# A change to a kernel

A Trainium2 kernel in raw Bass. Each change is traced through the code before it is run; then its result is given, and at the end why.

## The inputs

From the reference program:

~~~python
D_MODEL = 1024
BATCH = 1
SEQ = 512
DEPTH = 2
EPS = 1e-6
D_FF = 2816
RET_HEADS = 4
RET_DK = 128
RET_DV = 256
RET_QK = RET_HEADS * RET_DK
RET_V = RET_HEADS * RET_DV
RET_CHUNK = 128
ROPE_BASE = 10000.0
DIL_CONFIGS = ((128, 1), (512, 4), (2048, 16))
DIL_HEADS_PER_GROUP = 4
DIL_HEADS = DIL_HEADS_PER_GROUP * len(DIL_CONFIGS)
DIL_DH = 128
DIL_WIDTH = DIL_HEADS * DIL_DH
DIL_OUT = DIL_HEADS_PER_GROUP * DIL_DH
N_BUCKETS = 32
MAX_DISTANCE = 1024
NEG = -1e30
IN_SIZES = (RET_QK, RET_QK, RET_V, RET_V, DIL_WIDTH, DIL_WIDTH, DIL_WIDTH, D_MODEL, D_MODEL)
IN_WIDTH = sum(IN_SIZES)
IN_SPLITS = tuple(int(s) for s in np.cumsum(IN_SIZES)[:-1])
kernel_name = "hybrid_retention_dilated_macaron_encoder"
_drawn_inputs = setup_inputs
def setup_inputs(seed: int = 0) -> dict:
    key = jax.random.key(seed)
    ks = jax.random.split(key, 24)
    f32 = jnp.float32
    nrm = lambda k, shape, fan_in: jax.random.normal(k, shape, f32) * (fan_in ** -0.5)
    gain = lambda k, shape: 1.0 + 0.02 * jax.random.normal(k, shape, f32)
    decay_exp = (5.0 + jnp.arange(RET_HEADS, dtype=f32))[None, None, :] + \
        0.25 * jax.random.uniform(ks[9], (DEPTH, 2, RET_HEADS), f32)
    return {
        "x": jax.random.normal(ks[0], (BATCH, SEQ, D_MODEL), f32),
        "rel_bias": 0.2 * jax.random.normal(ks[1], (N_BUCKETS, DIL_HEADS), f32),
        "norm_ffn1": gain(ks[2], (DEPTH, D_MODEL)),
        "ffn1_gate": nrm(ks[3], (DEPTH, D_MODEL, D_FF), D_MODEL),
        "ffn1_up": nrm(ks[4], (DEPTH, D_MODEL, D_FF), D_MODEL),
        "ffn1_down": nrm(ks[5], (DEPTH, D_FF, D_MODEL), D_FF),
        "norm_mix": gain(ks[6], (DEPTH, D_MODEL)),
        "w_in": nrm(ks[7], (DEPTH, D_MODEL, IN_WIDTH), D_MODEL),
        "b_gate": 0.02 * jax.random.normal(ks[8], (DEPTH, 2 * D_MODEL), f32),
        "ret_decay_exp": decay_exp,
        "ret_norm": gain(ks[10], (DEPTH, RET_V)),
        "w_ret_o": nrm(ks[11], (DEPTH, RET_V, D_MODEL), RET_V),
        "dil_q_norm": gain(ks[12], (DEPTH, DIL_DH)),
        "dil_k_norm": gain(ks[13], (DEPTH, DIL_DH)),
        "w_dil_o": nrm(ks[14], (DEPTH, DIL_OUT, D_MODEL), DIL_OUT),
        "w_out": nrm(ks[15], (DEPTH, D_MODEL, D_MODEL), D_MODEL),
        "norm_ffn2": gain(ks[16], (DEPTH, D_MODEL)),
        "ffn2_gate": nrm(ks[17], (DEPTH, D_MODEL, D_FF), D_MODEL),
        "ffn2_up": nrm(ks[18], (DEPTH, D_MODEL, D_FF), D_MODEL),
        "ffn2_down": nrm(ks[19], (DEPTH, D_FF, D_MODEL), D_FF),
    }
def setup_inputs(seed=0):
    import zlib
    import numpy as np
    out = dict(_drawn_inputs(seed))
    spreads = {}
    factors = {'rel_bias': 3.463,
     'norm_ffn1': 3.932,
     'norm_mix': 2.862,
     'b_gate': 8.0,
     'ret_norm': 6.281,
     'dil_q_norm': 8.0,
     'dil_k_norm': 8.0,
     'norm_ffn2': 5.128}
    for name, (base, spread) in spreads.items():
        noise = np.random.default_rng([zlib.crc32(name.encode()), seed]).standard_normal(out[name].shape)
        drawn = base * np.exp(spread * noise) if base else spread * noise
        out[name] = __import__('jax').numpy.asarray(drawn.astype(out[name].dtype))
    for name, factor in factors.items():
        out[name] = (out[name] * factor).astype(out[name].dtype)
    return out
~~~

## The kernel

This version passes the check below. Parts that the changes do not touch are left out, as marked.

~~~python
import math
from typing import NamedTuple
import numpy as np
import concourse.bass as bass
from concourse import mybir
from contextlib import ExitStack
P = 128
SEQ, D_MODEL, DEPTH, D_FF = 512, 1024, 2, 2816
RET_HEADS, RET_DK, RET_DV = 4, 128, 256
DIL_GROUPS, DIL_HPG, DIL_DH = 3, 4, 128
N_BUCKETS, MAX_DISTANCE, EPS, NEG = 32, 1024, 1e-6, -1e30
KT = D_MODEL // P
NB = SEQ // P
C_RQ, C_RK, C_RV, C_RG = 0, 512, 1024, 2048
C_DQ, C_DK, C_DV, C_GR, C_GD = 3072, 4608, 6144, 7680, 8704
# ... lines 16 to 18 left out
NC, NT, WD = 2 * NB - 1, 2 * NB + 1, 2 * P
R_N = (0, 8, 16)
R_BG, R_RN, R_QN, R_KN, ROWS = 24, 40, 48, 49, 50
class Unit(NamedTuple):
    index: object
    slot: int
    turn: object
# ... lines 26 to 44 stand in the diff
          c_ident, c_cos, c_sin, c_onehot, c_dist, c_sel, out):
    fp32, f32r = mybir.dt.float32, mybir.dt.float32r
    ALU, ACT, AX = mybir.AluOpType, mybir.ActivationFunctionType, mybir.AxisListType
    ds = bass.ds
    x_spill = nc.dram_tensor("x_spill", [P, KT, SEQ], fp32, kind="Internal").ap()
    bias_diag = nc.dram_tensor("bias_diag", [DIL_GROUPS * DIL_HPG, NT * WD], fp32, kind="Internal")
# ... lines 51 to 54 left out
    win_v, reto_v, dilo_v, wout_v = (w.rearrange(rows, p=P) for w in (w_in, w_ret_o, w_dil_o, w_out))
# ... lines 56 to 59 left out
    with ctx:
        def sb(name, shape, dt=fp32):
            return ctx.enter_context(nc.sbuf_tensor(name, shape, dt))
        def sem(name):
            return ctx.enter_context(nc.semaphore(name))
        raw = sb("raw", [P, 2, 2048])
        w_hi = sb("w_hi", [P, 2, 2048], f32r)
        w_lo = sb("w_lo", [P, 2, 2048], f32r)
        xs = sb("xs", [P, KT, SEQ])
        h_hi = sb("h_hi", [P, KT, SEQ], f32r)
        h_lo = sb("h_lo", [P, KT, SEQ], f32r)
# ... lines 71 to 75 left out
        r_b = sb("r_b", [P, SEQ])
# ... lines 77 to 82 left out
        ident = sb("ident", [P, P])
        ones = sb("ones", [P, 2])
        eps_c = sb("eps_c", [P, 1])
        params = sb("params", [P, DEPTH * ROWS])
        par = sb("par", [P, ROWS])
        gq = sb("gq", [P, 1])
        work = sb("work", [P, 16, SEQ])
        flat = work[:, :, :].rearrange("p t n -> p (t n)")
        def tiny(name, n=NB):
            return sb(name, [P, n])
# ... lines 93 to 100 stand in the diff
        dexp = sb("dexp", [8, 2])
        d_e, d_y, d_w, d_ln, d_d, d_s, d_s2, d_p, d_lg, d_m = (
            sb(f"d_{k}", [56, 2]) for k in ("e", "y", "w", "ln", "d", "s", "s2", "p", "lg", "m"))
        PB = [ctx.enter_context(nc.psum_tensor(f"proj{i}", [P, SEQ], fp32)) for i in range(4)]
        AB = [ctx.enter_context(nc.psum_tensor(f"acc{i}", [P, SEQ], fp32)) for i in range(4)]
# ... lines 106 to 114 left out
        silu = work[:, 2:4, :]
        dil_v = work[:, 4:7, :].rearrange("p g (b n) -> p g b n", n=P)
        s_sb = flat[:, 7 * SEQ:7 * SEQ + 768]
# ... lines 118 to 127 stand in the diff
        onehot = xs[0:N_BUCKETS + 1, 0:5, :].rearrange("p t n -> p (t n)")[:, 0:NT * WD]
        bdiag = [work[0:12, t, :] for t in (8, 9, 13, 14, 15)]
        prow = work[0:DEPTH * ROWS, 10, 0:P]
        dist, dneg, dpos = cos_r[0:56, 0:WD], cos_r[0:56, WD:2 * WD], sin_r[0:56, 0:WD]
        ident_in, x_in, ones_set = sem("ident_in"), [sem("x_in0"), sem("x_in1")], sem("ones_set")
        bias_in, decay_in, dist_in, params_in, rope_in = (
            sem(k) for k in ("bias_in", "decay_in", "dist_in", "params_in", "rope_in"))
        relb_one = sem("relb_one")
        params_t, params_ready, dexp_t = sem("params_t"), sem("params_ready"), sem("dexp_t")
        bias_mm, bias_evicted, x_transposed = sem("bias_mm"), sem("bias_evicted"), sem("x_transposed")
# ... lines 138 to 143 stand in the diff
        norm_ln, norm_exp, norm_newton, norm_bcast = (sem(k) for k in ("norm_ln", "norm_exp", "norm_newton", "norm_bcast"))
        r_ready, rope_tables, r6_ready = sem("r_ready"), sem("rope_tables"), sem("r6_ready")
        gate_scaled, sig_ready, gated_ready, up_scaled = (sem(k) for k in ("gate_scaled", "sig_ready", "gated_ready", "up_scaled"))
        hidden_ready, hid_hi, hid_lo, ffn_x = (sem(k) for k in ("hidden_ready", "hid_hi", "hid_lo", "ffn_x"))
        x_spilled, x_restored = sem("x_spilled"), sem("x_restored")
        decay_landed, bias_landed = sem("decay_landed"), sem("bias_landed")
        swapped, rope_step, ret_v_ready, rg_scaled = (sem(k) for k in ("swapped", "rope_step", "ret_v_ready", "rg_scaled"))
        rg_sig, silu_ready, ret_s, ret_p, ret_pv = (sem(k) for k in ("rg_sig", "silu_ready", "ret_s", "ret_p", "ret_pv"))
        ret_o_read, ret_sum, ret_var, ret_ln, ret_exp, ret_newton, ret_bcast = (
            sem(k) for k in ("ret_o_read", "ret_sum", "ret_var", "ret_ln", "ret_exp", "ret_newton", "ret_bcast"))
        ret_sq_added, ret_qk_hi, ret_qk_lo, ret_pt_hi, ret_pt_lo, ret_v_hi_ready, ret_v_lo_ready = (
# ... lines 155 to 164 stand in the diff
            sem(k) for k in ("dil_t", "dil_t_act", "dil_t_dve", "dil_pv", "dil_hi", "dil_lo"))
        mg_scaled, mg_sig, mg_y, mg_sum, mg_hi_ready, mg_lo_ready, mix_x = (
            sem(k) for k in ("mg_scaled", "mg_sig", "mg_y", "mg_sum", "mg_hi_ready", "mg_lo_ready", "mix_x"))
        out_turned, out_copied, stored = sem("out_turned"), sem("out_copied"), sem("stored")
        block = ctx.enter_context(nc.Block())
        @block.sync
        def _(sp):
# ... lines 172 to 175 left out
            def slot(u, n=2048):
                return raw[:, u.slot:u.slot + 1, 0:n]
# ... lines 178 to 180 left out
            def two_cols128(u, w, layer, col0, col1):
                v = slot(u).rearrange("p o (k c) -> p o k c", c=2 * P)
                load(u, [(v[:, :, :, 0:P], w[:, ds(layer, 1), :, ds(col0, P)]),
                         (v[:, :, :, P:2 * P], w[:, ds(layer, 1), :, ds(col1, P)])])
# ... lines 185 to 190 stand in the diff
            def ffn(l, f):
# ... lines 192 to 194 left out
                with sp.Fori(0, PAIRS) as i:
                    for j in (0, 1):
                        at = lambda k: unit(l, base + 2 + 3 * j + k, i, 6, 24)
                        cols256(at(0), gate_v[f], l, (2 * i + j + 1) * GRP)
                        cols256(at(1), up_v[f], l, (2 * i + j + 1) * GRP)
# ... lines 200 to 216 stand in the diff
                two_cols128(u, win_v, l, C_GR + m * P, C_GD + m * P)
# ... lines 218 to 308 left out
        def _(pe):
            def three(o, s_hi, s_lo, m_hi, m_lo, start, stop):
                pe.matmul(o, s_hi, m_hi, start=start, stop=False)
                pe.matmul(o, s_hi, m_lo, start=False, stop=False)
                return pe.matmul(o, s_lo, m_hi, start=False, stop=stop)
            def begin(u):
                pe.wait_ge(weights_lo, u.index + 1 + LO_CREDIT)
            def tile_cols(u, bank, t, fresh=None, width=2 * P, between={}):
                for k in range(KT):
                    for step in between.get(k, ()):
                        step()
                    if fresh is not None:
                        pe.wait_ge(h_lo_ready, 8 * fresh + k + 1 + FREE)
                    c = k * width + t * P
# ... lines 323 to 328 stand in the diff
                    last = three(bank[:, 0:2 * P], h_hi[:, k, t], h_lo[:, k, t],
                                 w_hi[:, u.slot, c:c + 2 * P], w_lo[:, u.slot, c:c + 2 * P], k == 0, k == KT - 1)
                last.then_inc(tiles_done, 1)
            def norm_sums(N):
                pe.wait_ge(ssq_added, (KT - 1) * (N + 1))
                for b in range(NB):
                    last = pe.matmul(AB[0][:, b:b + 1], ssq[:, b * P:(b + 1) * P], ones[:, 0:1], start=True, stop=True)
                last.then_inc(norm_sum, 1)
            def spread(bank, col):
                for b in range(NB):
                    last = pe.matmul(bank[:, b * P:(b + 1) * P], col(b).to_broadcast([P, P]), ident[:, :],
                                     start=True, stop=True)
                return last
# ... lines 342 to 344 left out
            def ffn(l, f):
                base, q0, N = FFN_BASE[f], (2 * l + f) * GROUPS, 3 * l + 2 * f
                def gate(u, q, first=False):
                    begin(u)
                    for t in (0, 1):
                        pe.wait_ge(gate_scaled, 2 * q + t + 1)
                        tile_cols(u, PB[t], t, N if first else None)
                        if first:
                            (norm_sums, norm_spread)[t](N)
# ... lines 354 to 379 left out
                        down(at(2), q, j)
# ... lines 381 to 387 stand in the diff
                t = slice(b * P, (b + 1) * P)
                pe.matmul(AB[0][:, :], xs[:, 0, t], xs[:, 1, :], start=True, stop=True)
                pe.matmul(AB[1][:, 0:P], xs[:, 2, t], xs[:, 3, t], start=True, stop=True)
                pe.matmul(AB[1][:, P:2 * P], xs[:, 4, t], xs[:, 5, t], start=True, stop=True).then_inc(dil_s, 1)
            def dil_turn(H, b):
# ... lines 393 to 397 left out
                for c in (4, 5):
                    last = pe.transpose(AB[1][:, (c - 2) * P:(c - 1) * P], s_sb[:, c * P:(c + 1) * P], ident[:, :])
# ... lines 400 to 407 stand in the diff
                o = AB[3][:, b * P:(b + 1) * P]
                for a in range(NB):
# ... lines 410 to 420 left out
            def ret_values(H, n, a):
# ... lines 422 to 425 left out
                for e in (0, 1):
                    c = (a % 2) * RET_DV + e * P
# ... lines 428 to 455 stand in the diff
                if first is not None:
# ... lines 457 to 467 stand in the diff
                if prev:
# ... lines 469 to 484 left out
                    dil_scores(H - 1, 3)
# ... lines 486 to 554 stand in the diff
                    tile_cols(u, PB[t], t if at is None else at, width=width, between=between)
                def branch(u, M, t, k0, k1, col, between={}):
                    pe.wait_ge(mg_y, 2 * M + t + 1)
                    for k in range(k0, k1):
# ... lines 559 to 561 left out
                        last = three(PB[2 + t][:, :], w_hi[:, u.slot, c:c + P], w_lo[:, u.slot, c:c + P],
# ... lines 563 to 572 left out
                def wout(u, M, half):
                    begin(u)
                    pe.wait_ge(mg_lo_ready, M + 1)
                    for m in range(KT):
                        pe.wait_ge(mix_x, 8 * M + m + 5)
                        c = m * P
# ... lines 579 to 592 stand in the diff
                branch(u, M0, 0, 0, 8, 0, between={3: [turn(1)], 5: [values(1), scores(2)]})
# ... lines 594 to 645 left out
            for half, banks in enumerate((PB, AB)):
                pe.wait_ge(ffn_x, 8 + 8 * GROUPS * 2 * DEPTH - 4 * (1 - half))
                for r in range(NB):
                    for m in range(4):
                        last = pe.transpose(banks[r][:, m * P:(m + 1) * P], xs[:, 4 * half + m, r * P:(r + 1) * P], ident[:, :])
                    last.then_inc(out_turned, 1)
        @block.scalar
# ... lines 653 to 658 stand in the diff
                act.wait_ge(tiles_done, tile + 1 + FIRST_CREDIT)
            def start_norm(N, k, x_ready):
                for m in range(KT):
                    act.wait_ge(*x_ready(m))
                    act.activation(h_hi[:, m, :], xs[:, m, :], ACT.Copy,
                                   scale=par[:, R_N[k] + m:R_N[k] + m + 1]).then_inc(h_hi_ready, 1)
# ... lines 665 to 730 left out
            def scores_hi(H, n, a):
                act.wait_ge(ret_p, 4 * H + a + 1 + FREE)
                if a >= 2:
# ... lines 734 to 758 stand in the diff
                swap_halves(H, 1, T + 1)
# ... lines 760 to 769 left out
                if prev:
                    dil_copy(H - 1, 1)
# ... lines 772 to 778 stand in the diff
                for e in (0, 1):
                    act.wait_ge(rope_step, 6 * H + 6)
                    act.wait_ge(rg_scaled, 2 * H + e + 1)
# ... lines 782 to 831 stand in the diff
                    act.activation(mg_sigm[half][:, t, :], mg_gate[half][:, t, :], ACT.Sigmoid,
                                   bias=par[:, ds(m + R_BG + KT * t, 1)]).then_inc(mg_sig, 1)
                def merged_hi(M, half):
                    act.wait_ge(mg_sum, M + 1)
# ... lines 836 to 841 stand in the diff
                split(unit(l, MERGE_BASE + 2), 1024)
# ... lines 843 to 870 left out
                        blocks(i, j)
# ... lines 872 to 878 stand in the diff
                              x[0][:, c * 512:(c + 1) * 512].rearrange("(i r) d -> i r d", r=NB)).then_inc(x_in[c], 16)
            act.wait_ge(dstep, 1)
            act.activation(d_y[:, :], d_e[:, :], ACT.Exp, scale=-math.log(2.0)).then_inc(d_exp, 1)
# ... lines 882 to 903 left out
        def _(dve):
            def split(u, n=2048):
                dve.wait_ge(weights_hi, u.index + 1)
                dve.tensor_tensor(w_lo[:, u.slot, 0:n], raw[:, u.slot, 0:n], w_hi[:, u.slot, 0:n].bitcast(fp32),
                                  ALU.subtract).then_inc(weights_lo, 1)
            def done(tile):
                dve.wait_ge(tiles_done, tile + 1 + FIRST_CREDIT)
# ... lines 911 to 914 left out
            def newton(y, y0, a, b, var, counter, at):
                dve.scalar_tensor_tensor(a[:, :], y0[:, :], -0.5, y0[:, :], ALU.mult, ALU.mult).then_inc(counter, 1)
                dve.wait_ge(counter, at + 1)
                dve.tensor_tensor(b[:, :], a[:, :], var[:, :], ALU.mult).then_inc(counter, 1)
                dve.wait_ge(counter, at + 2)
                dve.scalar_tensor_tensor(y[:, :], b[:, :], 1.5, y0[:, :], ALU.add, ALU.mult).then_inc(counter, 1)
# ... lines 921 to 1007 left out
            def rope_lo(H, n, i):
                hi, lo = (k_hi, k_lo) if i else (q_split(y_hi_flat, n), q_split(y_lo_flat, n))
                dve.wait_ge(ret_qk_hi, 2 * H + i + 1)
                dve.tensor_tensor(lo, xs[:, 6 + i, :], hi.bitcast(fp32), ALU.subtract).then_inc(ret_qk_lo, 1)
            def ret_decay(H, a):
# ... lines 1013 to 1025 stand in the diff
                    norm_factor(first)
                    dve.wait_ge(norm_newton, 3 * first + 3)
                    dve.tensor_copy(r6[:, :].rearrange("p (t b) -> p t b", b=NB),
                                    r_col[:, :].unsqueeze(1).to_broadcast([P, 6, NB])).then_inc(r6_ready, 1)
# ... lines 1030 to 1049 left out
                rope_lo(H, n, 0)
                rope_lo(H, n, 1)
# ... lines 1052 to 1058 stand in the diff
                    dil_copy(H - 1, 2)
                done(T + 7)
                dve.tensor_tensor(silu[:, 1, :], PB[3][:, :], r_b[:, :], ALU.mult).then_inc(rg_scaled, 1)
# ... lines 1062 to 1064 left out
                for e in (0, 1):
                    dve.wait_ge(rg_sig, 2 * H + e + 1)
# ... lines 1067 to 1073 stand in the diff
                for a in (0, 2):
                    dve.tensor_tensor(v_lo[a // 2], work[:, a // 2, :],
                                      ret_v_hi[:, a:a + 2, :].rearrange("p b n -> p (b n)").bitcast(fp32),
# ... lines 1077 to 1107 stand in the diff
                    dve.tensor_tensor(ret_og[e], ret_og[e], AB[3][:, :], ALU.mult).then_inc(ret_y, 1)
# ... lines 1109 to 1121 stand in the diff
                    dve.tensor_tensor(mg_gate[half][:, t, :], PB[t][:, :], r_b[:, :], ALU.mult).then_inc(mg_scaled, 1)
                def merged(tile0, tile1, M, half):
# ... lines 1124 to 1191 left out
                        gained_lo(3 * l + 2, 2, m - 1)
                gained_lo(3 * l + 2, 2, KT - 1)
            dve.sem_inc(weights_lo, LO_CREDIT)
            for s in (gate_scaled, up_scaled, mg_scaled, mg_y):
                dve.sem_inc(s, 2)
            for s in (ret_p, dil_biased, ret_lo, dil_t_dve, dil_lo, h_lo_ready):
                dve.sem_inc(s, FREE)
            dve.sem_inc(mix_x, 8)
            dve.memset(ones[:, :], 1.0).then_inc(ones_set, 1)
# ... lines 1201 to 1300 left out
~~~

## The check

Each version is built for the chip and then run in the instruction-level simulator with its race detector on. The run must end, and the outputs must be finite and agree with the reference within bounds. A version can fail by a data race, a semaphore race, a deadlock, NaN or inf, wrong values, a read of memory that it has not written, or a refusal by the build. The simulator fills memory that was never written with NaN and refuses most reads of bytes that still belong to an earlier tile.

## Change 1, to the kernel above

~~~diff
--- before.py
+++ after.py
@@ -26,19 +26,28 @@
     tile: object
     before: int
 FFN_TILES = [2, 2] + [2, 2, 8] * (GROUPS - 1) + [8]
-HEAD_TILES = [2, 4, 2, 2, 2, 2, 1, 4]
+HEAD_TILES = [2, 4, 2, 4, 8, 4, 8, 4]
 MERGE_TILES = [2, 1, 1, 1, 1, 2, 8] + [2, 2, 8] * (KT - 2) + [8]
 TILES = FFN_TILES + HEAD_TILES * RET_HEADS + MERGE_TILES + FFN_TILES
 FFN_BASE = (0, len(FFN_TILES) + len(HEAD_TILES) * RET_HEADS + len(MERGE_TILES))
 HEAD_BASE = len(FFN_TILES)
 MERGE_BASE = HEAD_BASE + len(HEAD_TILES) * RET_HEADS
+QKV_UNITS = [HEAD_BASE + 8 * n + 3 + i for n in range(RET_HEADS) for i in range(5)]
 UNITS_LAYER, TILES_LAYER = len(TILES), sum(TILES)
 FIRST_CREDIT = 9
 FREE = 1
 LO_CREDIT = 2
+QKV = 3 * P
+QKV_PARTS = (((0, 0, 5),), ((0, 5, 8), (1, 0, 2)), ((1, 2, 6),), ((1, 6, 8), (2, 0, 3)), ((2, 3, 8),))
+QKV_WORDS = [sum(k1 - k0 for _, k0, k1 in parts) * QKV for parts in QKV_PARTS]
+QKV_DONE = (12, 24, 32)
+QKV_CREDIT = 4
+TURNS = ((0, 1), (2, 1), (1, 1), (3, 0), (4, 1), (5, 0))
 def unit(layer, fixed, loop=0, loop_units=0, loop_tiles=0):
+    def turns(first, last):
+        return sum(1 for i in range(first, last) if i % 2 == fixed % 2 and i not in QKV_UNITS)
     return Unit(layer * UNITS_LAYER + loop * loop_units + fixed, fixed % 2,
-                layer * (UNITS_LAYER // 2) + loop * (loop_units // 2) + fixed // 2,
+                layer * turns(0, UNITS_LAYER) + loop * turns(fixed, fixed + loop_units) + turns(0, fixed),
                 layer * TILES_LAYER + loop * loop_tiles + sum(TILES[:fixed]), TILES[fixed - 1])
 def build(nc, x, rel_bias, norm_ffn1, ffn1_gate, ffn1_up, ffn1_down, norm_mix, w_in, b_gate, ret_decay_exp,
           ret_norm, w_ret_o, dil_q_norm, dil_k_norm, w_dil_o, w_out, norm_ffn2, ffn2_gate, ffn2_up, ffn2_down,
@@ -93,8 +102,8 @@
         n_var, n_ln, n_exp, n_a, n_b, r_col = (tiny(f"n_{k}") for k in ("var", "ln", "exp", "a", "b", "r"))
         t_var, t_ln, t_exp, t_a, t_b, t_r = (tiny(f"t_{k}") for k in ("var", "ln", "exp", "a", "b", "r"))
         NQ = 2 * DIL_GROUPS * NB
-        q_raw, q_var, q_ln, q_exp, q_a, q_b, q_y, rqk, r6, rr6 = (
-            tiny(f"q_{k}", NQ) for k in ("raw", "var", "ln", "exp", "a", "b", "y", "rqk", "r6", "rr6"))
+        qk_ss, q_raw, q_var, q_ln, q_exp, q_a, q_b, q_y, rqk, r6, rr6 = (
+            tiny(f"q_{k}", NQ) for k in ("ss", "raw", "var", "ln", "exp", "a", "b", "y", "rqk", "r6", "rr6"))
         row_max, neg_max, den, rden = (tiny(k, 1) for k in ("row_max", "neg_max", "den", "rden"))
         relb = sb("relb", [N_BUCKETS + 1, 12])
         sel = sb("sel", [8, 56])
@@ -118,10 +127,9 @@
         p_t = flat[:, 7 * SEQ + 768:10 * SEQ]
         ret_pt = [work[:, 7, :], work[:, 8, :]]
         swap, rope_c = work[:, 10, :], work[:, 11, :]
-        qk_sq = [work[:, 12, :], work[:, 13, :]]
+        sq_out = work[:, 12:14, :]
         ret_og = [work[:, 10, :], work[:, 11, :]]
         ret_sq = [work[:, 9, :], work[:, 14, :]]
-        v2_t = work[:, 15, :]
         mg_gate, mg_sigm = [work[:, 0:2, :], work[:, 10:12, :]], [work[:, 2:4, :], work[:, 12:14, :]]
         mg_prod, merged_t = work[:, 14:16, :], work[:, 14, :]
         x_tok = work[:, 0:8, :].rearrange("p t n -> p (t n)").rearrange("p (r d) -> p r d", r=NB)
@@ -138,6 +146,7 @@
         dstep, d_exp, d_log, decay_done = sem("dstep"), sem("d_exp"), sem("d_log"), sem("decay_done")
         bias_out, decay_out, bias_exp, decay_exp = (sem(k) for k in ("bias_out", "decay_out", "bias_exp", "decay_exp"))
         raw_landed = [sem("raw_landed0"), sem("raw_landed1")]
+        qkv_landed = [sem(f"qkv_landed{i}") for i in range(5)]
         weights_hi, weights_lo, tiles_done = sem("weights_hi"), sem("weights_lo"), sem("tiles_done")
         par_ready, h_hi_ready, h_lo_ready = sem("par_ready"), sem("h_hi_ready"), sem("h_lo_ready")
         x_squared, ssq_added, norm_sum, norm_var = (sem(k) for k in ("x_squared", "ssq_added", "norm_sum", "norm_var"))
@@ -155,10 +164,9 @@
             sem(k) for k in ("ret_sq_added", "ret_qk_hi", "ret_qk_lo", "ret_pt_hi", "ret_pt_lo", "ret_v_hi_ready",
                              "ret_v_lo_ready"))
         ret_y, ret_hi, ret_lo = sem("ret_y"), sem("ret_hi"), sem("ret_lo")
-        qk_squared, qk_sum, qk_var, qk_ln, qk_exp, qk_newton = (
-            sem(k) for k in ("qk_squared", "qk_sum", "qk_var", "qk_ln", "qk_exp", "qk_newton"))
-        k_bcast, k_scaled, v01_ready, v2_scaled, v2_turned, v2_ready = (
-            sem(k) for k in ("k_bcast", "k_scaled", "v01_ready", "v2_scaled", "v2_turned", "v2_ready"))
+        qk_var, qk_ln, qk_exp, qk_newton = (sem(k) for k in ("qk_var", "qk_ln", "qk_exp", "qk_newton"))
+        qkv_read, qkv_copied, qk_squared, qk_reduced, qk_summed, k_scaled, qk_turned, qk_ready = (
+            sem(k) for k in ("qkv_read", "qkv_copied", "qk_squared", "qk_reduced", "qk_summed", "k_scaled", "qk_turned", "qk_ready"))
         dil_s, dil_biased, dil_max, dil_exp, dil_recip, dil_p = (
             sem(k) for k in ("dil_s", "dil_biased", "dil_max", "dil_exp", "dil_recip", "dil_p"))
         dil_t, dil_t_act, dil_t_dve, dil_pv, dil_hi, dil_lo = (
@@ -185,6 +193,15 @@
             def cols128(u, w, layer, col, kt):
                 v = slot(u, kt * P).rearrange("p o (k c) -> p o k c", c=P)
                 load(u, [(v[:, :, k:k + kt // 2, :], w[:, ds(layer, 1), k:k + kt // 2, ds(col, P)]) for k in (0, kt // 2)])
+            def qkv_cols(u, layer, n, i):
+                v = slot(u, 15 * P).rearrange("p o (k s c) -> p o k s c", s=3, c=P)
+                sp.wait_ge(weights_lo, u.index + 1)
+                at = 0
+                for g, k0, k1 in QKV_PARTS[i]:
+                    for s, col in enumerate((C_DQ, C_DK, C_DV)):
+                        sp.dma_start(v[:, :, at:at + k1 - k0, s, :],
+                                     win_v[:, ds(layer, 1), k0:k1, ds(col + 4 * g * P + n * P, P)]).then_inc(qkv_landed[i], 16)
+                    at += k1 - k0
             def down_rows(u, w, layer, g):
                 v = slot(u).rearrange("p o (k c) -> p o k c", c=D_MODEL)
                 load(u, [(v[:, :, t:t + 1, :], w[:, ds(layer, 1), ds(2 * g + t, 1), :]) for t in (0, 1)])
@@ -200,17 +217,14 @@
                         down_rows(at(2), down_v[f], l, 2 * i + j)
                 down_rows(unit(l, base + 32), down_v[f], l, GROUPS - 1)
             def head_units(l, n):
-                at = lambda k: unit(l, HEAD_BASE + k, n, 8, 19)
+                at = lambda k: unit(l, HEAD_BASE + k, n, 8, 36)
                 two_cols128(at(0), win_v, l, C_RQ + n * P, C_RK + n * P)
                 cols256(at(1), win_v, l, C_RV + n * RET_DV)
                 sp.wait_ge(ret_p, 4 * (4 * l + n) + FREE)
                 sp.dma_start(decay_sb[:, :, :, :], decay_full[:, ds(4 * l + n, 1), :, :]).then_inc(decay_landed, 16)
                 cols256(at(2), win_v, l, C_RG + n * RET_DV)
-                for g in range(DIL_GROUPS):
-                    col = 4 * g * P + n * P
-                    two_cols128(at(3 + g), win_v, l, C_DQ + col, C_DK + col)
-                cols128(at(6), win_v, l, C_DV + 8 * P + n * P, KT)
-                two_cols128(at(7), win_v, l, C_DV + n * P, C_DV + 4 * P + n * P)
+                for i in range(5):
+                    qkv_cols(at(3 + i), l, n, i)
                 sp.wait_ge(dil_biased, 12 * (4 * l + n) + FREE)
                 sp.dma_start(bias_sb[:, :, :, :], bias_full[:, ds(n, 1), :, :]).then_inc(bias_landed, 16)
             def merge_gates(u, l, m):
@@ -323,6 +337,12 @@
                     last = three(bank[:, :], w_hi[:, u.slot, c:c + P], w_lo[:, u.slot, c:c + P],
                                  h_hi[:, k, :], h_lo[:, k, :], k == 0, k == KT - 1)
                 last.then_inc(tiles_done, 1)
+            def tile_qkv(u, b, k0, k1, at):
+                for k in range(k0, k1):
+                    c, t = (at + k - k0) * QKV, slice(b * P, (b + 1) * P)
+                    last = three(PB[b][:, 0:QKV], h_hi[:, k, t], h_lo[:, k, t],
+                                 w_hi[:, u.slot, c:c + QKV], w_lo[:, u.slot, c:c + QKV], k == 0, k == KT - 1)
+                last.then_inc(tiles_done, 1)
             def tile_tokens(u, bank, b):
                 for k in range(KT):
                     c, t = k * 2 * P, slice(b * P, (b + 1) * P)
@@ -381,7 +401,7 @@
                 down(unit(l, base + 32), q0 + GROUPS - 1, 0)
             def dil_scores(H, b):
                 if b == 0:
-                    pe.wait_ge(k_scaled, 3 * H + 3)
+                    pe.wait_ge(qk_ready, 6 * H + 6)
                 else:
                     pe.wait_ge(dil_biased, 12 * H + 3 * b + FREE)
                     pe.wait_ge(dil_t_dve, 4 * H + b + FREE)
@@ -400,8 +420,7 @@
                 last.then_inc(dil_t, 1)
             def dil_values(H, b):
                 if b == 0:
-                    pe.wait_ge(v01_ready, 4 * H + 4 + 4)
-                    pe.wait_ge(v2_ready, H + 1)
+                    pe.wait_ge(qkv_read, 12 * H + 12 + QKV_CREDIT)
                     pe.wait_ge(ret_y, 4 * H + 2)
                 pe.wait_ge(dil_t_act, 4 * H + b + 1)
                 pe.wait_ge(dil_t_dve, 4 * H + b + 1 + FREE)
@@ -428,28 +447,36 @@
                     last = three(AB[2 + e][:, :], ret_v_hi[:, a, e * P:(e + 1) * P], v_lo[a // 2][:, c:c + P],
                                  pt_split(y_hi_flat, n, a), pt_split(y_lo_flat, n, a), a == 0, a == NB - 1)
                 last.then_inc(ret_pv, 1)
-            def qk_sums(H, i):
+            def qk_turn(H, i):
+                x, bank = TURNS[i]
+                if x % 2:
+                    pe.wait_ge(k_scaled, 3 * H + x // 2 + 1)
+                else:
+                    pe.wait_ge(qkv_copied, 12 * H + 4 * (x // 2) + 4)
                 if i == 0:
                     pe.wait_ge(dil_t_dve, 4 * H + FREE)
-                pe.wait_ge(qk_squared, 6 * H + i + 1)
+                elif i == 3:
+                    pe.wait_ge(ret_var, H + 1)
+                else:
+                    pe.wait_ge(qk_ready, 6 * H + (0, 1, 2, 2, 3, 4)[i])
                 for b in range(NB):
-                    last = pe.matmul(AB[1][:, 4 * i + b:4 * i + b + 1], qk_sq[i % 2][:, b * P:(b + 1) * P], ones[:, 0:1],
-                                     start=True, stop=True)
-                last.then_inc(qk_sum, 1)
-            def k_spread(H, g, bank):
-                spread(bank, lambda b: rqk[:, (2 * g + 1) * NB + b:(2 * g + 1) * NB + b + 1]).then_inc(k_bcast, 1)
+                    last = pe.transpose(AB[bank][:, b * P:(b + 1) * P], xs[:, x, b * P:(b + 1) * P], ident[:, :])
+                last.then_inc(qk_turned, 1)
+            def bank_read(H, g, b):
+                pe.wait_ge(qkv_read, 12 * H + 4 * g + b + 1 + QKV_CREDIT)
             def heads(l, n, prev, first=None):
                 H = 4 * l + n
-                at = lambda k: unit(l, HEAD_BASE + k, n, 8, 19)
+                at = lambda k: unit(l, HEAD_BASE + k, n, 8, 36)
                 u = at(0)
                 begin(u)
-                pe.wait_ge(v01_ready, 4 * H + 2)
-                tile_cols(u, PB[0], 0, first)
+                bank_read(H - 1, 2, 0)
+                turns = lambda: [qk_turn(H - 1, i) for i in (4, 5)]
+                tile_cols(u, PB[0], 0, first, between={5: [turns]} if prev else {})
                 if first is not None:
                     norm_sums(first)
                 if prev:
                     dil_scores(H - 1, 0)
-                pe.wait_ge(v01_ready, 4 * H + 3)
+                bank_read(H - 1, 2, 1)
                 tile_cols(u, PB[1], 1)
                 if prev:
                     dil_turn(H - 1, 0)
@@ -457,11 +484,12 @@
                     norm_spread(first)
                 u = at(1)
                 begin(u)
-                pe.wait_ge(v01_ready, 4 * H + 4)
+                bank_read(H - 1, 2, 2)
                 tile_tokens(u, PB[2], 0)
                 if prev:
                     dil_values(H - 1, 0)
                     dil_scores(H - 1, 1)
+                bank_read(H - 1, 2, 3)
                 tile_tokens(u, PB[3], 1)
                 pe.wait_ge(rope_step, 6 * H + 1)
                 tile_tokens(u, PB[0], 2)
@@ -486,69 +514,63 @@
                 u = at(3)
                 begin(u)
                 pe.wait_ge(ret_v_ready, 4 * H + 3)
-                tile_cols(u, PB[0], 0)
+                tile_qkv(u, 0, 0, 5, 0)
+                pe.wait_ge(ret_v_ready, 4 * H + 4)
+                tile_qkv(u, 1, 0, 5, 0)
                 if prev:
                     dil_turn(H - 1, 3)
-                pe.wait_ge(ret_v_ready, 4 * H + 4)
-                tile_cols(u, PB[1], 1)
+                pe.wait_ge(rg_scaled, 2 * H + 1)
+                tile_qkv(u, 2, 0, 5, 0)
+                pe.wait_ge(rg_scaled, 2 * H + 2)
+                tile_qkv(u, 3, 0, 5, 0)
                 if prev:
                     dil_values(H - 1, 3)
                 ret_scores(H, n, 0)
                 u = at(4)
                 begin(u)
-                pe.wait_ge(rg_scaled, 2 * H + 1)
-                tile_cols(u, PB[2], 0)
-                qk_sums(H, 0)
+                for b in range(NB):
+                    tile_qkv(u, b, 5, 8, 0)
                 ret_scores(H, n, 1)
                 ret_values(H, n, 0)
-                pe.wait_ge(rg_scaled, 2 * H + 2)
-                tile_cols(u, PB[3], 1)
-                qk_sums(H, 1)
+                for b in range(NB):
+                    bank_read(H, 0, b)
+                    tile_qkv(u, b, 0, 2, 3)
                 ret_scores(H, n, 2)
                 ret_values(H, n, 1)
                 u = at(5)
                 begin(u)
-                pe.wait_ge(qk_squared, 6 * H + 1)
-                tile_cols(u, PB[0], 0)
-                qk_sums(H, 2)
+                tile_qkv(u, 0, 2, 6, 0)
+                tile_qkv(u, 1, 2, 6, 0)
                 ret_scores(H, n, 3)
                 ret_values(H, n, 2)
-                pe.wait_ge(qk_squared, 6 * H + 2)
-                tile_cols(u, PB[1], 1)
-                qk_sums(H, 3)
+                tile_qkv(u, 2, 2, 6, 0)
+                tile_qkv(u, 3, 2, 6, 0)
                 ret_values(H, n, 3)
+                qk_turn(H, 0)
                 u = at(6)
                 begin(u)
-                pe.wait_ge(qk_squared, 6 * H + 3)
-                tile_cols(u, PB[2], 0, width=P)
-                qk_sums(H, 4)
-                u = at(7)
-                begin(u)
-                pe.wait_ge(qk_squared, 6 * H + 4)
-                tile_tokens(u, PB[3], 0)
-                qk_sums(H, 5)
+                for b in range(NB):
+                    tile_qkv(u, b, 6, 8, 0)
                 pe.wait_ge(ret_sq_added, H + 1)
                 pe.wait_ge(ret_p, 4 * H + 4 + FREE)
                 for b in range(NB):
                     last = pe.matmul(AB[0][:, b:b + 1], ret_sq[0][:, b * P:(b + 1) * P], ones[:, 0:1],
                                      start=True, stop=True)
                 last.then_inc(ret_sum, 1)
-                pe.wait_ge(qk_squared, 6 * H + 5)
-                tile_tokens(u, PB[0], 1)
-                pe.wait_ge(v2_scaled, H + 1)
                 for b in range(NB):
-                    last = pe.transpose(AB[2][:, b * P:(b + 1) * P], v2_t[:, b * P:(b + 1) * P], ident[:, :])
-                last.then_inc(v2_turned, 1)
-                pe.wait_ge(qk_squared, 6 * H + 6)
-                tile_tokens(u, PB[1], 2)
+                    bank_read(H, 1, b)
+                    tile_qkv(u, b, 0, 3, 2)
+                u = at(7)
+                begin(u)
+                tile_qkv(u, 0, 3, 8, 0)
+                qk_turn(H, 1)
+                tile_qkv(u, 1, 3, 8, 0)
                 pe.wait_ge(ret_newton, 3 * H + 3)
                 spread(AB[3], lambda b: t_r[:, b:b + 1]).then_inc(ret_bcast, 1)
-                pe.wait_ge(qk_newton, 4 * H + 4)
-                k_spread(H, 0, AB[1])
-                tile_tokens(u, PB[2], 3)
-                k_spread(H, 1, AB[0])
-                pe.wait_ge(v2_ready, H + 1)
-                k_spread(H, 2, AB[2])
+                qk_turn(H, 2)
+                tile_qkv(u, 2, 3, 8, 0)
+                qk_turn(H, 3)
+                tile_qkv(u, 3, 3, 8, 0)
             def merge(l):
                 def gate(u, M, t, at=None, width=2 * P, between={}):
                     pe.wait_ge(mg_scaled, 2 * M + t + 1)
@@ -579,14 +601,15 @@
                         three(AB[m % 4][:, :], w_hi[:, u.slot, c:c + P], w_lo[:, u.slot, c:c + P],
                               mg_hi[:, half, :], mg_lo[:, half, :], True, True).then_inc(tiles_done, 1)
                 M0, H = KT * l, 4 * l + 3
-                pe.wait_ge(v01_ready, 4 * 4 * (l + 1) + 4)
+                bank_read(H, 2, 1)
+                turns = lambda: [qk_turn(H, i) for i in (4, 5)]
                 turn = lambda b: lambda: dil_turn(H, b)
                 values = lambda b: lambda: dil_values(H, b)
                 scores = lambda b: lambda: dil_scores(H, b)
                 u = unit(l, MERGE_BASE)
                 begin(u)
-                gate(u, M0, 0, between={3: [scores(0)]})
-                gate(u, M0, 1, between={2: [turn(0)], 4: [values(0), scores(1)]})
+                gate(u, M0, 0, between={3: [turns], 7: [scores(0)]})
+                gate(u, M0, 1, between={4: [turn(0)], 6: [values(0), scores(1)]})
                 u = unit(l, MERGE_BASE + 1)
                 begin(u)
                 pe.wait_ge(ret_lo, 8 * (l + 1) + FREE)
@@ -653,6 +676,11 @@
         def _(act):
             def split(u, n=2048):
                 act.wait_ge(raw_landed[u.slot], 32 * (u.turn + 1))
+                act.wait_ge(tiles_done, u.tile - u.before + FIRST_CREDIT)
+                act.activation(w_hi[:, u.slot, 0:n], raw[:, u.slot, 0:n], ACT.Copy).then_inc(weights_hi, 1)
+            def split_qkv(u, H, i):
+                n = QKV_WORDS[i]
+                act.wait_ge(qkv_landed[i], 48 * len(QKV_PARTS[i]) * (H + 1))
                 act.wait_ge(tiles_done, u.tile - u.before + FIRST_CREDIT)
                 act.activation(w_hi[:, u.slot, 0:n], raw[:, u.slot, 0:n], ACT.Copy).then_inc(weights_hi, 1)
             def done(tile):
@@ -734,25 +762,43 @@
                     act.wait_ge(ret_pv, 4 * H + a - 1)
                 place, source = y_tile(n, a % 2, 1 + a // 2, ret_pt[a % 2])
                 act.activation(place, source, ACT.Copy).then_inc(ret_pt_hi, 1)
-            def qk_tile(H, i, tile, bank):
-                done(tile)
-                act.activation(xs[:, i, :], bank[:, :], ACT.Copy,
-                               scale=gq[:, 0:1] if i % 2 == 0 else par[:, R_KN:R_KN + 1])
-                if i >= 2:
-                    act.wait_ge(qk_sum, 6 * H + i - 1)
-                act.activation(qk_sq[i % 2], bank[:, :], ACT.Square).then_inc(qk_squared, 1)
-            def v01(H, b, tile, bank):
-                done(tile)
-                act.activation(dil_v[:, 0:2, b, :], bank[:, 0:2 * P].rearrange("p (g n) -> p g n", g=2), ACT.Copy,
-                               scale=r_col[:, b:b + 1]).then_inc(v01_ready, 1)
+            def qkv(H, g, b, tile):
+                done(tile + QKV_DONE[g] + b)
+                act.activation(xs[:, 2 * g:2 * g + 2, b * P:(b + 1) * P], PB[b][:, 0:2 * P].rearrange("p (i n) -> p i n", i=2),
+                               ACT.Copy).then_inc(qkv_copied, 1)
+                act.activation(dil_v[:, g, b, :], PB[b][:, 2 * P:3 * P], ACT.Copy,
+                               scale=r_col[:, b:b + 1]).then_inc(qkv_read, 1)
+            def qk_square(H, g):
+                act.wait_ge(qkv_copied, 12 * H + 4 * g + 4)
+                act.activation(sq_out, xs[:, 2 * g:2 * g + 2, :], ACT.Square).then_inc(qk_squared, 1)
+            def qk_square_sum(H, g, b):
+                act.wait_ge(qkv_copied, 12 * H + 4 * g + b + 1)
+                for i in (0, 1):
+                    c = (2 * g + i) * NB + b
+                    act.activation(sq_out[:, i, 0:P], xs[:, 2 * g + i, b * P:(b + 1) * P], ACT.Square,
+                                   accum_out=qk_ss[:, c:c + 1]).then_inc(qk_summed, 1)
+            def qk_turned_copy(H, i):
+                x, bank = TURNS[i]
+                act.wait_ge(qk_turned, 6 * H + i + 1)
+                act.activation(xs[:, x, :], AB[bank][:, :], ACT.Copy,
+                               scale=par[:, R_KN:R_KN + 1] if x % 2 else gq[:, 0:1]).then_inc(qk_ready, 1)
+            def qk_powers(H, part):
+                c = slice(0, 4 * NB) if part == 0 else slice(4 * NB, NQ)
+                act.wait_ge(qk_var, 4 * H + 2 * part + 2)
+                act.activation(q_ln[:, c], q_var[:, c], ACT.Ln).then_inc(qk_ln, 1)
+                act.wait_ge(qk_ln, 2 * H + part + 1)
+                act.activation(q_exp[:, c], q_ln[:, c], ACT.Exp, scale=-0.5).then_inc(qk_exp, 1)
             def heads(l, n, prev, first=None):
                 H = 4 * l + n
-                at = lambda k: unit(l, HEAD_BASE + k, n, 8, 19)
+                at = lambda k: unit(l, HEAD_BASE + k, n, 8, 36)
                 T = at(0).tile
                 split(at(1))
                 if first is not None:
                     norm_factor(first)
                     norm_copy(first)
+                if prev:
+                    qk_turned_copy(H - 1, 4)
+                    qk_turned_copy(H - 1, 5)
                 swap_halves(H, 0, T)
                 if prev:
                     dil_exps(H - 1, 0)
@@ -772,7 +818,7 @@
                 ret_values(H, 3, T + 5, PB[1])
                 if prev:
                     dil_exps(H - 1, 2)
-                split(at(3))
+                split_qkv(at(3), H, 0)
                 if prev:
                     dil_copy(H - 1, 2)
                     dil_exps(H - 1, 3)
@@ -782,50 +828,56 @@
                     act.activation(work[:, 10 + e, :], silu[:, e, :], ACT.Sigmoid).then_inc(rg_sig, 1)
                 if prev:
                     dil_copy(H - 1, 3)
-                split(at(4))
+                split_qkv(at(4), H, 1)
                 act.wait_ge(ret_v_ready, 4 * H + 4)
                 act.activation(ret_v_hi[:, :, :], ret_v, ACT.Copy).then_inc(ret_v_hi_ready, 1)
-                act.wait_ge(x_spilled, 16 * (l + 1))
-                qk_tile(H, 0, T + 8, PB[0])
                 if prev:
                     dil_out(H - 1, n - 1)
-                qk_tile(H, 1, T + 9, PB[1])
-                split(at(5))
                 scores_hi(H, n, 0)
-                qk_tile(H, 2, T + 10, PB[2])
+                split_qkv(at(5), H, 2)
+                for b in range(NB):
+                    qkv(H, 0, b, T)
+                qk_square(H, 0)
                 scores_hi(H, n, 1)
-                qk_tile(H, 3, T + 11, PB[3])
-                split(at(6), 1024)
                 scores_hi(H, n, 2)
-                qk_tile(H, 4, T + 12, PB[0])
+                split_qkv(at(6), H, 3)
                 scores_hi(H, n, 3)
-                qk_tile(H, 5, T + 13, PB[1])
+                qk_turned_copy(H, 0)
                 act.wait_ge(ret_pv, 4 * H + 4)
                 for e in (0, 1):
                     act.activation(ret_sq[e], AB[2 + e][:, :], ACT.Square).then_inc(ret_o_read, 1)
+                qkv(H, 1, 0, T)
+                qkv(H, 1, 1, T)
                 for e in (0, 1):
                     act.activation(ret_og[e], AB[2 + e][:, :], ACT.Copy,
                                    scale=par[:, ds(2 * n + R_RN + e, 1)]).then_inc(ret_o_read, 1)
-                split(at(7))
-                v01(H, 0, T + 15, PB[3])
+                qkv(H, 1, 2, T)
+                qkv(H, 1, 3, T)
+                act.wait_ge(qk_reduced, 2 * H + 1)
+                qk_square(H, 1)
+                split_qkv(at(7), H, 4)
                 act.wait_ge(ret_var, H + 1)
                 act.activation(t_ln[:, :], t_var[:, :], ACT.Ln).then_inc(ret_ln, 1)
                 act.wait_ge(ret_ln, H + 1)
                 act.activation(t_exp[:, :], t_ln[:, :], ACT.Exp, scale=-0.5).then_inc(ret_exp, 1)
-                act.wait_ge(qk_var, 2 * H + 2)
-                act.activation(q_ln[:, :], q_var[:, :], ACT.Ln).then_inc(qk_ln, 1)
-                act.wait_ge(qk_ln, H + 1)
-                act.activation(q_exp[:, :], q_ln[:, :], ACT.Exp, scale=-0.5).then_inc(qk_exp, 1)
-                v01(H, 1, T + 16, PB[0])
-                act.wait_ge(v2_turned, H + 1)
-                act.activation(dil_v[:, 2, :, :].rearrange("p b n -> p (b n)"), AB[2][:, :], ACT.Copy).then_inc(v2_ready, 1)
+                qk_powers(H, 0)
                 split(at(8))
-                v01(H, 2, T + 17, PB[1])
-                v01(H, 3, T + 18, PB[2])
+                qkv(H, 2, 0, T)
+                qk_square_sum(H, 2, 0)
+                qk_turned_copy(H, 1)
+                qkv(H, 2, 1, T)
+                qk_square_sum(H, 2, 1)
+                qk_turned_copy(H, 2)
+                qkv(H, 2, 2, T)
+                qk_square_sum(H, 2, 2)
+                qk_turned_copy(H, 3)
                 for e in (0, 1):
                     act.wait_ge(ret_y, 4 * H + 3 + e)
                     place, source = y_tile(n, e, 4, ret_og[e])
                     act.activation(place, source, ACT.Copy).then_inc(ret_hi, 1)
+                qkv(H, 2, 3, T)
+                qk_square_sum(H, 2, 3)
+                qk_powers(H, 1)
             def merge(l):
                 def gate(M, m, t, half):
                     act.wait_ge(mg_scaled, 2 * M + t + 1 + 2)
@@ -836,6 +888,8 @@
                     act.activation(mg_hi[:, half, :], merged_t, ACT.Copy).then_inc(mg_hi_ready, 1)
                 M0, H = KT * l, 4 * l + 3
                 split(unit(l, MERGE_BASE + 1), 1024)
+                qk_turned_copy(H, 4)
+                qk_turned_copy(H, 5)
                 dil_exps(H, 0)
                 dil_copy(H, 0)
                 dil_exps(H, 1)
@@ -872,7 +926,7 @@
                 blocks(2, 0)
                 blocks(2, 1, 1024)
                 split(unit(l, MERGE_BASE + 26))
-            act.sem_inc(v01_ready, 4)
+            act.sem_inc(qkv_read, QKV_CREDIT)
             act.dma_start(ident[:, :], c_ident).then_inc(ident_in, 16)
             for c in (0, 1):
                 act.dma_start(x_tok[:, :, c * 512:(c + 1) * 512],
@@ -1013,13 +1067,39 @@
                 dve.wait_ge(ret_s, 4 * H + a + 1)
                 dve.scalar_tensor_tensor(ret_pt[a % 2], AB[0][:, :], RET_DK ** -0.5, decay_f[:, (3 - a) * P:(7 - a) * P],
                                          ALU.mult, ALU.mult).then_inc(ret_p, 1)
+            def qk_reduce(H, g):
+                dve.wait_ge(qk_squared, 2 * H + g + 1)
+                dve.tensor_reduce(qk_ss[:, 2 * g * NB:(2 * g + 2) * NB], sq_out.rearrange("p i (b n) -> p (i b) n", b=NB),
+                                  axis=AX.X, op=ALU.add).then_inc(qk_reduced, 1)
+            def qk_vars(H, part, l):
+                c = slice(0, 4 * NB) if part == 0 else slice(4 * NB, NQ)
+                if part == 0:
+                    dve.wait_ge(qk_reduced, 2 * H + 2)
+                else:
+                    dve.wait_ge(qk_summed, 8 * H + 8)
+                dve.wait_ge(r6_ready, 2 * l + 2)
+                dve.scalar_tensor_tensor(q_raw[:, c], qk_ss[:, c], 1.0 / DIL_DH, rr6[:, c], ALU.mult, ALU.mult).then_inc(qk_var, 1)
+                dve.wait_ge(qk_var, 4 * H + 2 * part + 1)
+                dve.tensor_scalar(q_var[:, c], q_raw[:, c], EPS, None, ALU.add).then_inc(qk_var, 1)
+            def qk_factors(H, part):
+                c = slice(0, 4 * NB) if part == 0 else slice(4 * NB, NQ)
+                dve.wait_ge(qk_exp, 2 * H + part + 1)
+                newton(q_y[:, c], q_exp[:, c], q_a[:, c], q_b[:, c], q_var[:, c], qk_newton, 8 * H + 4 * part)
+                dve.wait_ge(qk_newton, 8 * H + 4 * part + 3)
+                dve.tensor_tensor(rqk[:, c], q_y[:, c], r6[:, c], ALU.mult).then_inc(qk_newton, 1)
+                dve.wait_ge(qk_newton, 8 * H + 4 * part + 4)
+                for g in ((0, 1), (2,))[part]:
+                    dve.wait_ge(qkv_copied, 12 * H + 4 * g + 4)
+                    k = xs[:, 2 * g + 1, :].rearrange("p (b n) -> p b n", b=NB)
+                    r = rqk[:, (2 * g + 1) * NB:(2 * g + 2) * NB].unsqueeze(2).to_broadcast([P, NB, P])
+                    dve.tensor_tensor(k, k, r, ALU.mult).then_inc(k_scaled, 1)
             def scores_lo(H, n, a):
                 dve.wait_ge(ret_pt_hi, 4 * H + a + 1)
                 dve.tensor_tensor(pt_split(y_lo_flat, n, a), ret_pt[a % 2], pt_split(y_hi_flat, n, a).bitcast(fp32),
                                   ALU.subtract).then_inc(ret_pt_lo, 1)
             def heads(l, n, prev, first=None):
                 H = 4 * l + n
-                at = lambda k: unit(l, HEAD_BASE + k, n, 8, 19)
+                at = lambda k: unit(l, HEAD_BASE + k, n, 8, 36)
                 T = at(0).tile
                 split(at(1))
                 if first is not None:
@@ -1052,7 +1132,7 @@
                 if prev:
                     dil_softmax(H - 1, 2)
                     dil_divide(H - 1, 2)
-                split(at(3))
+                split(at(3), QKV_WORDS[0])
                 done(T + 6)
                 dve.tensor_tensor(silu[:, 0, :], PB[2][:, :], r_b[:, :], ALU.mult).then_inc(rg_scaled, 1)
                 if prev:
@@ -1067,7 +1147,7 @@
                     dve.tensor_tensor(silu[:, e, :], silu[:, e, :], work[:, 10 + e, :], ALU.mult).then_inc(silu_ready, 1)
                 if prev:
                     dil_copy(H - 1, 3)
-                split(at(4))
+                split(at(4), QKV_WORDS[1])
                 if prev:
                     dil_out(H - 1, n - 1)
                 dve.wait_ge(ret_v_hi_ready, H + 1)
@@ -1077,31 +1157,24 @@
                                       ALU.subtract).then_inc(ret_v_lo_ready, 1)
                 dve.wait_ge(decay_landed, 16 * H + 16)
                 ret_decay(H, 0)
-                split(at(5))
                 scores_lo(H, n, 0)
+                split(at(5), QKV_WORDS[2])
                 ret_decay(H, 1)
                 scores_lo(H, n, 1)
+                qk_reduce(H, 0)
                 ret_decay(H, 2)
-                split(at(6), 1024)
                 scores_lo(H, n, 2)
+                split(at(6), QKV_WORDS[3])
                 ret_decay(H, 3)
                 scores_lo(H, n, 3)
-                split(at(7))
-                done(T + 14)
-                dve.tensor_tensor(v2_t, PB[2][:, :], r_b[:, :], ALU.mult).then_inc(v2_scaled, 1)
                 dve.wait_ge(ret_sum, H + 1)
                 dve.tensor_scalar(t_var[:, :], AB[0][:, 0:NB], 1.0 / RET_DV, EPS, ALU.mult, ALU.add).then_inc(ret_var, 1)
-                dve.wait_ge(qk_sum, 6 * H + 6)
-                dve.wait_ge(r6_ready, 2 * l + 2)
-                dve.scalar_tensor_tensor(q_raw[:, :], AB[1][:, 0:NQ], 1.0 / DIL_DH, rr6[:, :], ALU.mult, ALU.mult).then_inc(qk_var, 1)
-                dve.wait_ge(qk_var, 2 * H + 1)
-                dve.tensor_scalar(q_var[:, :], q_raw[:, :], EPS, None, ALU.add).then_inc(qk_var, 1)
+                qk_reduce(H, 1)
+                qk_vars(H, 0, l)
+                split(at(7), QKV_WORDS[4])
                 dve.wait_ge(ret_exp, H + 1)
                 newton(t_r, t_exp, t_a, t_b, t_var, ret_newton, 3 * H)
-                dve.wait_ge(qk_exp, H + 1)
-                newton(q_y, q_exp, q_a, q_b, q_var, qk_newton, 4 * H)
-                dve.wait_ge(qk_newton, 4 * H + 3)
-                dve.tensor_tensor(rqk[:, :], q_y[:, :], r6[:, :], ALU.mult).then_inc(qk_newton, 1)
+                qk_factors(H, 0)
                 split(at(8))
                 dve.wait_ge(ret_bcast, H + 1)
                 for e in (0, 1):
@@ -1109,13 +1182,12 @@
                 for e in (0, 1):
                     dve.wait_ge(ret_y, 4 * H + 1 + e)
                     dve.tensor_tensor(ret_og[e], ret_og[e], silu[:, e, :], ALU.mult).then_inc(ret_y, 1)
-                for g, bank in enumerate((AB[1], AB[0], AB[2])):
-                    dve.wait_ge(k_bcast, 3 * H + g + 1)
-                    dve.tensor_tensor(xs[:, 2 * g + 1, :], xs[:, 2 * g + 1, :], bank[:, :], ALU.mult).then_inc(k_scaled, 1)
                 for e in (0, 1):
                     dve.wait_ge(ret_hi, 2 * H + e + 1)
                     dve.tensor_tensor(y_lo[:, ds(2 * n + e, 1), :], ret_og[e].unsqueeze(1),
                                       y_hi[:, ds(2 * n + e, 1), :].bitcast(fp32), ALU.subtract).then_inc(ret_lo, 1)
+                qk_vars(H, 1, l)
+                qk_factors(H, 1)
             def merge(l):
                 def gate(tile, t, half):
                     done(tile)
~~~

### Trace

1. Hunks in order.
- Constants: `HEAD_TILES` sums to 36 instead of 19; `QKV_*`, `TURNS` are new; `unit` counts turns without the QKV units.
- Buffers: `qk_ss` [P, 24] added; `qk_sq` becomes `sq_out` (`work` 12:14); `v2_t` goes.
- Semaphores: five `qkv_landed`; the `qk_*`/`qkv_*` set replaces the `v01`/`v2`/`k_bcast` set.
- SP: `qkv_cols` fills units 3 to 7.
- PE: `tile_qkv` on PB[0..3], `qk_turn` on AB[0], AB[1], `bank_read`, a new order in `heads`, a new start of `merge`.
- ACT: `split_qkv`, `qkv`, squares, turned copies, `qk_powers`; the printed `x_spilled` wait goes.
- DVE: `qk_reduce`, `qk_vars`, `qk_factors`; the old v2, variance and k-scaling code goes.

2. Do turn and tile counts still agree? With `HEAD_BASE` 33, units 33+k are QKV for k=3..7. Odd-parity units per head are k=0,2,4,6, of which 0 and 2 use `raw_landed`; even parity leaves k=1. For `at(8)`, fixed=41: `turns(41, 49)` is 2 (units 41, 43), so n=3 gives `turns(0,41)+6`, which equals `turns(0,65)`, the turn of `MERGE_BASE`=65. Its `before` is `TILES[40]`=4, the size of unit 7. FFN and merge windows of 6 contain no QKV unit, so they keep 3. Per layer the counts are 54 and 50, matching the skipped units (8 and 12 of 62). This closes.

3. Does the QKV load fill what is split? `QKV_WORDS` are 1920, 1920, 1536, 1920, 1920 of the 2048-word slot. In unit 4, g0 k=5..7 sits at blocks 0..2 and g1 k=0,1 at 3,4; `tile_qkv(u, b, 0, 2, 3)` reads the latter. Unit 6 uses at=0 for k=6,7 and at=2 for g2 k=0..2. All agree. `qkv_landed[i]` gets 3 DMAs of 16 per part, hence 48·len per head, as ACT waits. Closed.

4. Tiles within a head: unit 3 gives T+8..11; unit 4 gives T+12..15 and T+16..19; unit 5 T+20..23; unit 6 T+24..27 and T+28..31; unit 7 T+32..35. The closing tiles of g0, g1, g2 are 12+b, 24+b and 32+b, equal to `QKV_DONE`. Each bank holds one group with `k == 0` starting and `k == KT - 1` stopping; intervening matmuls use AB banks, so no other `first_mm` clears PB bits. Columns are 384, within a bank.

5. PB reuse: can g1 overwrite g0 before both ACT reads? `bank_read(H, 0, b)` waits 12H+b+5. Credit 4 plus `qkv(H,0,b)` as increment 12H+b+1 reaches exactly that, and the increment is on the second read of a FIFO engine. For the next head, `bank_read(H-1, 2, 0)` is 12H+1; at H=0 the credit meets it. Do PB[2] and PB[3] race with `branch`? Its unit is split on ACT after `qkv(H,2,3)`, and `begin` waits for that unit's lo half. Closed by ACT's order plus `begin`.

6. Unit 3 takes PB[0], PB[1] after `ret_v_ready` 4H+3, 4H+4 and PB[2], PB[3] after the two `rg_scaled` counts: the last readers.

7. Layout: does the new arithmetic match? `tile_qkv` has tokens stationary, so PB[b] is [token, q|k|v]. Squares reduce over dh into column (2g+i)·4+b, the `r6` order. `sq_out` is contiguous, so `p (i b) n` is a legal view. k is multiplied per token by `rqk`, transposed, then scaled per dh by `par[:, R_KN]`; q by `gq`. v is token-major with `r_col`. It is the old product in another order.

8. AB banks for `TURNS`: bank 1 takes i=0,1,2,4 and bank 0 i=3,5. i=0 waits `dil_t_dve`; i=1 waits `qk_ready` 6H+1, i=2 6H+2, i=4 6H+3 (copy of i=2), i=5 6H+4 (copy of i=3). i=3 waits `ret_var`, the last read of AB[0]. `dil_scores` waits 6H+6. AB[3] for `ret_bcast` depends on `ret_newton`, which follows ACT's `ret_og` copies. Closed.

9. In-place use of `xs`: could a raw q or k be replaced too early? DVE scales k only after `qk_exp`, which follows both reduces (part 0) or `qk_summed` 8H+8 (part 1). PE reads k after `k_scaled`. The old head's `xs` and `dil_v` are read by `dil_scores(H-1,3)` and `dil_values(H-1,3)`, issued before tile T+12, so `done` orders `qkv` behind them.

10. `sq_out`: ACT's second square waits `qk_reduced` 2H+1. The first `qk_square_sum` follows `qk_powers(H,0)`, whose `qk_var` follows reduce 2H+2. That fills `qk_ss` 0..15 by DVE and 16..23 by ACT before any read.

11. Counters: `qk_var` 4 per head (4H+2part+1, +2), `qk_newton` 8 per head, `qk_ln` and `qk_exp` 2, all as waited. `newton` slices its operands again with `[:, :]`, legal on slices.

12. Deadlock walk. ACT: split 5 needs T+12 tiles; `qkv(H,0,*)` needs unit 4, already split. DVE `qk_reduce(H,0)` sits between `scores_lo` 1 and `ret_decay` 2; ACT squares before `scores_hi(1)`. ACT split 6 needs T+20, and PE's second half of unit 4 needs only the qkv reads. DVE split 6 precedes `ret_decay` 3, ACT split 6 precedes `scores_hi(3)`. `qk_turned_copy(H,0)` follows PE `ret_values(3)`. Split 7 needs T+24; split 8 needs T+32, which unit 6 supplies.

13. In unit 7, `qk_turn` 1 needs `qk_ready` 6H+1; turn 2 needs `k_scaled` 3H+1, from `qk_powers(H,0)` before split 8, and copy 1, which ACT reaches after tile T+32. Turn 3 needs `k_scaled` 3H+2. `qk_powers(H,1)` needs DVE `qk_vars` after `ret_lo`, fed by `ret_hi` earlier on ACT. Next head: turns 4 and 5 at k=5 meet `k_scaled` 3H+3 independently of the new splits. In merge they run at k=3, before `scores(0)`. No cycle.

14. The dropped `x_spilled` wait: can `qkv` overwrite `xs` during the spill? ACT first passes `rope_step` 6H+6 and `ret_p`. The rope results read by `rope_lo` are in `xs[:, 6 + i]`, also part of the spilled tensor; the writer and its wait are left out, so this is not proved by printed lines. Nothing printed shows it open, and any safe writer of tile 6 must already follow the spill.

15. No fault follows from the printed lines. The riskiest new access is ACT's overwrite of `xs` with no spill wait of its own, ordered through `rope_step` if the unseen writer waits; the riskiest visible one, PB[b] refilled by the next group, is closed by `bank_read`. The forecast is a pass.

Verdict before the run: it passes the check (chance of passing: 82 in 100).

### Result

The version passed the check. It also gave the right result on a Trainium2 chip.

## Why change 1 passed

A near version failed with a data race:

~~~text
PsumBankConflict: PSUM bank conflict (core 0): DVE READ(proj0) and the earlier Activation READ(proj0) both use PSUM bank 0, partitions 0-31, and nothing orders them: the earlier instruction is Activation instruction #147 and engine DVE is only synchronized with Activation instructions through #144.
Prior Instruction I-5231 : ACT Activation out=[dt.float32@work_set+2048:[[8192, 128], [1, 128]]] in=[dt.float32@proj0_set+256:[[512, 128], [1, 128]], 0, dt.float32@n_r_set:[[4, 128], [1, 1]], 0] func=ActivationFunctionType.Copy  update:S[qkv_squared]++1
[cut]
~~~

From that version to this one (the hunks that bear on the fault; 12 others are left out):

~~~diff
--- before.py
+++ after.py
@@ -766,9 +765,17 @@
             def qkv(H, g, b, tile):
                 done(tile + QKV_DONE[g] + b)
+                act.activation(xs[:, 2 * g:2 * g + 2, b * P:(b + 1) * P], PB[b][:, 0:2 * P].rearrange("p (i n) -> p i n", i=2),
+                               ACT.Copy).then_inc(qkv_copied, 1)
+                act.activation(dil_v[:, g, b, :], PB[b][:, 2 * P:3 * P], ACT.Copy,
+                               scale=r_col[:, b:b + 1]).then_inc(qkv_read, 1)
+            def qk_square(H, g):
+                act.wait_ge(qkv_copied, 12 * H + 4 * g + 4)
+                act.activation(sq_out, xs[:, 2 * g:2 * g + 2, :], ACT.Square).then_inc(qk_squared, 1)
+            def qk_square_sum(H, g, b):
+                act.wait_ge(qkv_copied, 12 * H + 4 * g + b + 1)
                 for i in (0, 1):
                     c = (2 * g + i) * NB + b
-                    act.activation(sq_out[i], PB[b][:, i * P:(i + 1) * P], ACT.Square, accum_out=qk_ss[:, c:c + 1])
-                act.activation(dil_v[:, g, b, :], PB[b][:, 2 * P:3 * P], ACT.Copy,
-                               scale=r_col[:, b:b + 1]).then_inc(qkv_squared, 1)
+                    act.activation(sq_out[:, i, 0:P], xs[:, 2 * g + i, b * P:(b + 1) * P], ACT.Square,
+                                   accum_out=qk_ss[:, c:c + 1]).then_inc(qk_summed, 1)
             def qk_turned_copy(H, i):
                 x, bank = TURNS[i]
@@ -1054,11 +1068,14 @@
                 dve.scalar_tensor_tensor(ret_pt[a % 2], AB[0][:, :], RET_DK ** -0.5, decay_f[:, (3 - a) * P:(7 - a) * P],
                                          ALU.mult, ALU.mult).then_inc(ret_p, 1)
-            def qkv_copy(H, g, b, tile):
-                done(tile + QKV_DONE[g] + b)
-                dve.tensor_copy(xs[:, 2 * g:2 * g + 2, b * P:(b + 1) * P],
-                                PB[b][:, 0:2 * P].rearrange("p (i n) -> p i n", i=2)).then_inc(qkv_copied, 1)
+            def qk_reduce(H, g):
+                dve.wait_ge(qk_squared, 2 * H + g + 1)
+                dve.tensor_reduce(qk_ss[:, 2 * g * NB:(2 * g + 2) * NB], sq_out.rearrange("p i (b n) -> p (i b) n", b=NB),
+                                  axis=AX.X, op=ALU.add).then_inc(qk_reduced, 1)
             def qk_vars(H, part, l):
                 c = slice(0, 4 * NB) if part == 0 else slice(4 * NB, NQ)
-                dve.wait_ge(qkv_squared, 12 * H + (8, 12)[part] + QKV_CREDIT)
+                if part == 0:
+                    dve.wait_ge(qk_reduced, 2 * H + 2)
+                else:
+                    dve.wait_ge(qk_summed, 8 * H + 8)
                 dve.wait_ge(r6_ready, 2 * l + 2)
                 dve.scalar_tensor_tensor(q_raw[:, c], qk_ss[:, c], 1.0 / DIL_DH, rr6[:, c], ALU.mult, ALU.mult).then_inc(qk_var, 1)
@@ -1143,8 +1160,7 @@
                 scores_lo(H, n, 0)
                 split(at(5), QKV_WORDS[2])
-                for b in range(NB):
-                    qkv_copy(H, 0, b, T)
                 ret_decay(H, 1)
                 scores_lo(H, n, 1)
+                qk_reduce(H, 0)
                 ret_decay(H, 2)
                 scores_lo(H, n, 2)
@@ -1152,8 +1168,7 @@
                 ret_decay(H, 3)
                 scores_lo(H, n, 3)
-                for b in range(NB):
-                    qkv_copy(H, 1, b, T)
                 dve.wait_ge(ret_sum, H + 1)
                 dve.tensor_scalar(t_var[:, :], AB[0][:, 0:NB], 1.0 / RET_DV, EPS, ALU.mult, ALU.add).then_inc(ret_var, 1)
+                qk_reduce(H, 1)
                 qk_vars(H, 0, l)
                 split(at(7), QKV_WORDS[4])
@@ -1162,6 +1177,4 @@
                 qk_factors(H, 0)
                 split(at(8))
-                qkv_copy(H, 2, 0, T)
-                qkv_copy(H, 2, 1, T)
                 dve.wait_ge(ret_bcast, H + 1)
                 for e in (0, 1):
@@ -1170,10 +1183,8 @@
                     dve.wait_ge(ret_y, 4 * H + 1 + e)
                     dve.tensor_tensor(ret_og[e], ret_og[e], silu[:, e, :], ALU.mult).then_inc(ret_y, 1)
-                qkv_copy(H, 2, 2, T)
                 for e in (0, 1):
                     dve.wait_ge(ret_hi, 2 * H + e + 1)
                     dve.tensor_tensor(y_lo[:, ds(2 * n + e, 1), :], ret_og[e].unsqueeze(1),
                                       y_hi[:, ds(2 * n + e, 1), :].bitcast(fp32), ALU.subtract).then_inc(ret_lo, 1)
-                qkv_copy(H, 2, 3, T)
                 qk_vars(H, 1, l)
                 qk_factors(H, 1)
~~~

The place most easily broken was the evacuation of `PB[b]`, where one finished tile feeds q, k and v. Both readers now sit in `qkv` on ScalarE: the `ACT.Copy` into `xs` with `.then_inc(qkv_copied, 1)`, then the one into `dil_v` with `.then_inc(qkv_read, 1)`. VectorE sums groups 0 and 1 from `sq_out` in SBUF through `qk_reduce`, and ScalarE sums group 2 from `xs` in `qk_square_sum`, so no second engine reads the bank. `bank_read` holds TensorE off until the last read, except that in `merge` the `begin` of the branch unit does so for `PB[2]` and `PB[3]`.

The near version had ScalarE square and copy out of `PB[b]` while VectorE's `qkv_copy` read the same bank. Both waited only for `done(tile + QKV_DONE[g] + b)`, and no semaphore stood between them. Its message names the ScalarE instruction I-5231, #147, reading `proj0_set+256` into `work_set+2048` with `qkv_squared`: the `dil_v` copy for g=0, b=0. The VectorE read is likely `qkv_copy(H, 0, 0, T)`; the message prints only `READ(proj0)`, with VectorE synchronized through #144.

The deciding rule comes from the message and the Trainium skill's PSUM page: two engines on one bank and quadrant collide even when both only read, at disjoint columns too.

The trace in hindsight. Step 5 decided it, treating both reads as ScalarE's ("both ACT reads") and closing the refill with `bank_read`. It never asked whether a second engine reads the bank, the near version's fault.

Step 12 is false at "needs only the qkv reads": in TensorE's program `ret_scores(H, n, 1)` and `ret_values(H, n, 0)` come before that half. ScalarE's `scores_hi` 0 and VectorE's `ret_decay` 0 and `scores_lo` 0 precede split 6, so no cycle follows.

Step 13 is false at "turns 4 and 5 at k=5 meet `k_scaled` 3H+3": turn 4 has x=4 and waits `qkv_copied` 12H+12; only turn 5 waits `k_scaled` 3H+3.

Step 14 rested on left-out lines; the passing run settles its spill doubt for the simulator.

To carry over. When one PSUM tile's evacuation is divided into several reads, check which engine makes each read: two engines released by the same matmul semaphore collide where they share a bank and quadrant, even if both only read disjoint columns, so keep such reads on one engine or order them with a semaphore.
